# A change to a kernel

A Trainium2 kernel in raw Bass. Each change is traced through the code before it is run; then its result is given, and at the end why.

## The inputs

From the reference program:

~~~python
D_MODEL = 1024
BATCH = 1
SEQ = 512
DEPTH = 1
GRID_W = 64
CTX_LEN = 256
M_HEADS = 8
M_QK_DIM = 64
M_V_DIM = 128
M_QK = M_HEADS * M_QK_DIM
M_V = M_HEADS * M_V_DIM
M_CHUNK = 64
H_HEADS = 8
H_K_DIM = 128
H_V_DIM = 128
H_K = H_HEADS * H_K_DIM
H_V = H_HEADS * H_V_DIM
H_CHUNK = 16
FFN_HIDDEN = 2816
N_MOD = 9
EPS = 1e-6
PROJ_SIZES = (M_QK, M_QK, M_V, M_V, 2 * M_HEADS, 2 * M_HEADS,
              H_K, 2 * H_K, H_V, H_V, D_MODEL, D_MODEL)
ATTN_HEADS = 8
KV_HEADS = 2
HEAD_DIM = 64
Q_PER_KV = ATTN_HEADS // KV_HEADS
ATTN_WIDTH = ATTN_HEADS * HEAD_DIM
KV_WIDTH = KV_HEADS * HEAD_DIM
SSM_WIDTH = D_MODEL - ATTN_WIDTH
SSM_GROUP = 16
SSM_GROUPS = SSM_WIDTH // SSM_GROUP
SSM_STATE = 64
CMP_BLOCK = 32
CMP_STRIDE = 16
CMP_HIDDEN = 256
SEL_BLOCK = 64
SEL_TOPN = 16
WINDOW = 512
Q_BLOCK = 128
FORCE_SCORE = 1.0e4
ROPE_THETA = 10000.0
FFN_DIM = 2816
CONV_WIDTH = 3
NORM_EPS = 1e-6
IN_WIDTH = ATTN_WIDTH + 6 * KV_WIDTH + 3 * ATTN_HEADS + SSM_WIDTH
def setup_inputs(seed=0):
    out = dict(first_inputs(seed))
    for name, value in second_inputs(seed + 1).items():
        if name != "x":
            out[name + "_2"] = value
    return out
def setup_inputs(seed=0):
    import zlib
    import numpy as np
    out = dict(_drawn_inputs(seed))
    spreads = {}
    factors = {'lam_re_2': 200.0,
     'lam_im_2': 32.24,
     'log_step_2': 38.008,
     'b_re_2': 36.68,
     'b_im_2': 38.072,
     'c_re_2': 37.624,
     'c_im_2': 37.152}
    for name, (base, spread) in spreads.items():
        noise = np.random.default_rng([zlib.crc32(name.encode()), seed]).standard_normal(out[name].shape)
        drawn = base * np.exp(spread * noise) if base else spread * noise
        out[name] = jnp.asarray(drawn.astype(out[name].dtype))
    for name, factor in factors.items():
        out[name] = (out[name] * factor).astype(out[name].dtype)
    return out
~~~

## The kernel

This version passes the check below. Parts that the changes do not touch are left out, as marked.

~~~python
import math
from contextlib import ExitStack
import numpy as np
import concourse.bass as bass
from concourse import mybir
F32 = mybir.dt.float32
FR = mybir.dt.float32r
U8 = mybir.dt.uint8
ALU = mybir.AluOpType
ACT = mybir.ActivationFunctionType
AX = mybir.AxisListType
D = 1024
KT = 8
TL = 512
TC = 256
# ... lines 16 to 60 left out
def shape_constants():
# ... lines 62 to 74 left out
    half = 32
# ... lines 76 to 105 left out
def tiles(w, width):
# ... lines 107 to 127 left out
    out["ada"] = tiles(f["ada_w"][0][:, 0:2048], 256)
# ... lines 129 to 186 left out
    vec = {
        "cc": np.stack([f["c"][0].reshape(8, 128).T, f["c_ctx"].reshape(8, 128).T], 2).reshape(128, 16),
        "c2": cols(f["c_2"][0]),
        "ada_b": cols(f["ada_b"][0]), "ada2_b": cols(f["b_ada_2"][0]),
        "g_ffn1": cols(f["ffn1_norm"][0]), "g_mix": cols(f["mix_norm"][0]),
        "g_ffn2": cols(f["ffn2_norm"][0]), "g_fin": cols(f["final_norm"]),
# ... lines 193 to 215 left out
    def of(self, *event):
        self.n += self.by
        if self.value.setdefault(event, self.n) != self.n:
            raise ValueError(f"{event} happens twice")
        return self.sem, self.by
    def at(self, *event):
        return self, self.value.get(event, 0)
# ... lines 223 to 230 left out
    def wait_ge(self, signal, value):
        if self.counting:
            return
        if value <= 0:
            raise ValueError(f"no such event of {signal.value}")
        if self.met.get(id(signal), 0) < value:
            self.met[id(signal)] = value
            self.e.wait_ge(signal.sem, value)
class Ring:
    def __init__(self, bufs):
        self.bufs, self.of = list(bufs), {}
        self.rewind()
    def rewind(self):
        self.free = [(i, ()) for i in range(len(self.bufs))]
    def take(self, w, *key):
        i, events = self.free.pop(0)
        for signal, *event in events:
            w.wait_ge(*signal.at(*event))
        self.of[key] = i
        return self.bufs[i]
    def give(self, key, *events):
        self.free.append((self.of[key], events))
    def __call__(self, *key):
        return self.bufs[self.of.get(key, 0)]
def mm(e, out, l, r, st, sp):
    return e.matmul(out, l, r, start=st, stop=sp)
class Ffn:
    def __init__(self, name, win, wout, groups, xs, hid, **more):
        self.name, self.groups, self.xs, self.hid = name, groups, xs, hid
        self.win, self.wout = win, wout
        self.tiles = []
# ... lines 262 to 266 left out
        self.more = more
def program(nc, dr, out_dram):
    ctx = ExitStack()
    with ctx:
        build(nc, dr, out_dram, ctx)
def build(nc, dr, out_dram, ctx):
    signals, rings = [], []
    def sig(name, by=1):
        signals.append(Signal(ctx.enter_context(nc.semaphore(name)), by))
        return signals[-1]
# ... lines 277 to 281 left out
    held = []
    count = [0]
    def al(name, n, dt=F32):
        c = nc.sbuf_tensor(f"{name}{count[0]}", [128, n], dt)
        count[0] += 1
        t = c.__enter__()
        held.append(c)
        return t[:, :]
    def back_to(level):
        while len(held) > level:
            held.pop().__exit__(None, None, None)
# ... lines 293 to 296 left out
    def rows(ap, k):
        return ap.rearrange("p (k t) -> p k t", k=k)
# ... lines 299 to 314 left out
    def vec(n):
        o, c = VOFF[n]
        return VECS[:, o:o + c]
# ... lines 318 to 320 left out
    ident, ones = cst("ident"), cst("ones")
# ... lines 322 to 324 left out
    mod, mod2 = sm(144), sm(48)
    modv = mod.rearrange("p (f c) -> p f c", c=2)
    cs, cs2 = sm(16), sm(8)
    csv = cs.rearrange("p (k c) -> p k c", c=2)
    a1l, a1c, aml, amc, a2l, b1a, b2a = [sm(8) for _ in range(7)]
# ... lines 330 to 337 left out
    def m1(i, c=0):
        return modv[:, 8 * i:8 * i + 8, c]
    def m2(i):
        return mod2[:, 8 * i:8 * i + 8]
    XC = al("xc", KT * TC)
    xcv = rows(XC, KT)
    after_x = len(held)
    CB = [al("cb", 1024) for _ in range(2)]
    JUNK = al("junk", 1024)
    s5t = {n: JUNK[:, 32 * i:32 * i + 32] for i, n in
           enumerate(("st", "mag", "p2", "k", "are", "aim", "den", "nr", "t1", "t2"))}
    after_stats = len(held)
    al("other", 4 * 2048)
    Q1X = [al("q", TL) for _ in range(KT)]
    al("other", KT * TL)
    Q1C = [al("q", TC) for _ in range(KT)]
    back_to(after_stats)
# ... lines 355 to 363 stand in the diff
        r = al(name + "r", n, FR)
        back_to(len(held) - 1)
        return r, al(name, n)
    X1H, X1L = al("x1h", KT * TL, FR), None
    X1L, XMF = twice("x1l", KT * TL)
    x1h, x1l, xmf = rows(X1H, KT), rows(X1L, KT), rows(XMF, KT)
    after_x1 = len(held)
    C1H, C1L = al("c1h", KT * TC, FR), al("c1l", KT * TC, FR)
    c1h, c1l = rows(C1H, KT), rows(C1L, KT)
    after_c1 = len(held)
    VB = [al("v", 6 * 256).rearrange("p (i c) -> p i c", i=6) for _ in range(2)]
    after_v = len(held)
# ... lines 376 to 517 left out
    back_to(base)
# ... lines 519 to 521 left out
    back_to(0)
    banks = ring([p[:, :] for p in PS])
    slots = ring([WR[:, SLOT * i:SLOT * i + SLOT] for i in range(NSLOT)])
    landed = [sig(f"w{i}", 16) for i in range(NSLOT)]
    ld, xld, cld = sig("ld", 16), sig("xld", 16), sig("cld", 16)
    ldc, ldc2 = sig("ldc", 16), sig("ldc2", 16)
    setup = sig("setup")
# ... lines 529 to 535 stand in the diff
    upP, dnP = sig("ffn_up"), sig("ffn_down")
    siluA, gateV, gateP = sig("ffn_silu"), sig("ffn_gate"), sig("ffn_gate_pool")
    hidA, hidP = sig("ffn_hid_hi"), sig("ffn_hid_lo")
    accV = sig("ffn_acc")
    convA, convV = sig("conv_act"), sig("conv_dve")
    cgV, cgA = sig("s5_const_dve"), sig("s5_const_act")
    def weight(key):
        i = slots.of.get((key,), 0)
        return slots.bufs[i][:, 0:key[2]], landed[i].at(key)
    def load(e, w, key, *done):
        ap = slots.take(w, key)
# ... lines 547 to 563 stand in the diff
        e.dma_start(ap[:, 0:896], dr["m8"]).then_inc(*landed[slots.of[(m,)]].of(m))
        slots.give((m,), (m8P, "m8"))
    def pool_start(e, w):
        ap, there = weight(("m8", 0, 896))
        w.wait_ge(*there)
# ... lines 569 to 571 left out
    def act_square(e, w, name, src, T, k, sq, gain=1.0):
        e.activation(sq[k], src[:, k, :], ACT.Square, scale=gain).then_inc(*statA.of(name, k))
    def dve_square(e, w, name, T, k, sq):
        if k:
            w.wait_ge(*statA.at(name, 0))
            w.wait_ge(*statA.at(name, k))
            if k >= 2:
                w.wait_ge(*statV.at(name, k - 1))
            e.tensor_tensor(sq[0], sq[0], sq[k], ALU.add).then_inc(*statV.of(name, k))
    def pe_squares(e, w, name, T, n_k, sq, free=None):
        b = banks.take(w, name)
        w.wait_ge(*statV.at(name, n_k - 2))
        mm(e, b[:, 0:T], ones128, sq[0], True, False)
        w.wait_ge(*statA.at(name, n_k - 1))
        mm(e, b[:, 0:T], ones128, sq[n_k - 1], False, True).then_inc(*statP.of(name))
        banks.give((name,), free or (statA, name, "ln"))
    def act_rsqrt(e, w, name, src, T, width, rs):
        e.activation(rs[:, 0:T], src[:, 0:T], ACT.Ln, scale=1.0 / width, bias=eps).then_inc(*statA.of(name, "ln"))
        w.wait_ge(*statA.at(name, "ln"))
        e.activation(rs[:, 0:T], rs[:, 0:T], ACT.Exp, scale=-0.5).then_inc(*statA.of(name, "exp"))
    def act_stat(e, w, name, src, T, n_k, width, sq, rs, bank):
        for k in range(n_k):
# ... lines 594 to 603 stand in the diff
        e.activation(cs2, vec("c2"), ACT.Silu).then_inc(*smallA.of("cs2"))
        e.activation(s5t["st"], vec("lstep"), ACT.Exp).then_inc(*cgA.of("st"))
        w.wait_ge(*setup.at("lb_sub1"))
        e.activation(e0, e0, ACT.Exp).then_inc(*smallA.of("e0"))
        e.activation(e1, e1, ACT.Exp).then_inc(*smallA.of("e1"))
        w.wait_ge(*cgV.at("lre"))
        e.activation(s5t["mag"], s5c["ls"], ACT.Exp).then_inc(*cgA.of("mag"))
        e.activation(s5c["mag8"], s5c["ls"], ACT.Exp, scale=float(CH)).then_inc(*cgA.of("mag8"))
        w.wait_ge(*cgV.at("p2"))
        e.activation(s5t["are"], s5t["p2"], ACT.Sin, scale=TWO_PI).then_inc(*cgA.of("cos"))
        e.activation(s5t["aim"], s5c["ph"], ACT.Sin, scale=TWO_PI).then_inc(*cgA.of("sin"))
        logs(e)
        w.wait_ge(*setup.at("eps"))
# ... lines 617 to 656 stand in the diff
        e.tensor_scalar(dst, v, 0.5, None, ALU.mult).then_inc(*setup.of(name))
    def dve_s5_const(e, w):
        lre, lim, c = vec("lam_re"), vec("lam_im"), {**s5t, **s5c}
        tt = e.tensor_tensor
        w.wait_ge(*cgA.at("st"))
# ... lines 662 to 666 left out
        e.tensor_scalar(c["k"], c["ph"], MAGIC, MAGIC, ALU.add, ALU.subtract).then_inc(*cgV.of("round"))
        w.wait_ge(*cgV.at("round"))
        tt(c["ph"], c["ph"], c["k"], ALU.subtract).then_inc(*cgV.of("ph"))
# ... lines 670 to 672 left out
        e.tensor_scalar(c["k"], c["p2"], MAGIC, MAGIC, ALU.add, ALU.subtract).then_inc(*cgV.of("round2"))
        w.wait_ge(*cgV.at("round2"))
        tt(c["p2"], c["p2"], c["k"], ALU.subtract).then_inc(*cgV.of("p2"))
# ... lines 676 to 696 left out
        tt(c["t1"], c["t1"], c["t2"], ALU.subtract).then_inc(*cgV.of("im"))
# ... lines 698 to 701 left out
        e.tensor_scalar(c["k"], c["ph8"], MAGIC, MAGIC, ALU.add, ALU.subtract).then_inc(*cgV.of("round8"))
        w.wait_ge(*cgV.at("round8"))
        tt(c["ph8"], c["ph8"], c["k"], ALU.subtract).then_inc(*cgV.of("all"))
    def dve_start(e, w):
        w.wait_ge(*ld.at("vec"))
        e.memset(eps, EPS).then_inc(*setup.of("eps"))
        e.tensor_tensor(mx, lbl[:, :, 0, :], lbl[:, :, 1, :], ALU.max).then_inc(*setup.of("lb_max"))
        w.wait_ge(*setup.at("lb_max"))
        e.tensor_tensor(e0, lbl[:, :, 0, :], mx, ALU.subtract).then_inc(*setup.of("lb_sub0"))
        e.tensor_tensor(e1, lbl[:, :, 1, :], mx, ALU.subtract).then_inc(*setup.of("lb_sub1"))
        w.wait_ge(*smallA.at("e1"))
        w.wait_ge(*setup.at("lb_sub1"))
        e.tensor_tensor(mx, e0, e1, ALU.add).then_inc(*setup.of("lb_sum"))
        w.wait_ge(*setup.at("lb_sum"))
        e.reciprocal(mx, mx).then_inc(*setup.of("lb_inv"))
        w.wait_ge(*setup.at("lb_inv"))
        e.tensor_tensor(lb, e0, mx, ALU.mult).then_inc(*setup.of("lb"))
        w.wait_ge(*setup.at("lb"))
        e.tensor_scalar(olb, lb, -1.0, 1.0, ALU.mult, ALU.add).then_inc(*setup.of("olb"))
# ... lines 721 to 735 stand in the diff
    cbL, cbA = [sig(f"cb{i}", 16) for i in range(2)], sig("cb_act")
    def dve_mv(e, w, n):
        if n >= len(MV):
            return
        name, u, nv = MV[n]
        ap, there = weight((name, u, 2048))
        w.wait_ge(*cbA.at("c2" if n >= MV_2 else "c"))
        w.wait_ge(*there)
        for j in range(2):
            wv = ap[:, 1024 * j:1024 * j + 1024]
# ... lines 746 to 753 left out
    def dve_mv_first(e, w):
        w.wait_ge(*mvV.at(3, 1, 1))
        e.tensor_tensor(modv[:, 16:24, :], modv[:, 16:24, :],
                        vec("ada_b")[:, 16:24].unsqueeze(2).to_broadcast([128, 8, 2]), ALU.add).then_inc(*setup.of("mod_1"))
        w.wait_ge(*setup.at("mod_1"))
        half(e, w, "h1l", m1(2), h1l)
        half(e, w, "h1c", m1(2, 1), h1c)
    def dve_mv_end(e, w):
        w.wait_ge(*mvV.at(len(MV) - 1, 1, 0))
        e.tensor_tensor(modv[:, 24:72, 0], modv[:, 24:72, 0], vec("ada_b")[:, 24:72], ALU.add).then_inc(*setup.of("mod_l"))
        e.tensor_tensor(modv[:, 24:40, 1], modv[:, 24:40, 1], vec("ada_b")[:, 24:40], ALU.add).then_inc(*setup.of("mod_c"))
        e.tensor_tensor(mod2, mod2, vec("ada2_b"), ALU.add).then_inc(*setup.of("mod2"))
        w.wait_ge(*setup.at("mod2"))
# ... lines 767 to 772 left out
    def split_hi(e, w, key, half_):
        ap, there = weight(key)
        hi, lo = half_.take(w, key)
        w.wait_ge(*there)
        e.activation(hi[:, 0:key[2]], ap, ACT.Copy).then_inc(*hiA.of(key))
    def split_lo(e, w, key, half_):
        ap, there = weight(key)
        hi, lo = half_(key)
        w.wait_ge(*hiA.at(key))
        e.tensor_tensor(lo[:, 0:key[2]], ap, hi[:, 0:key[2]].bitcast(F32), ALU.subtract).then_inc(*loV.of(key))
    def split_hi1(e, w, key, high):
        ap, there = weight(key)
        hi = high.take(w, key)
        w.wait_ge(*there)
        e.activation(hi[:, 0:key[2]], ap, ACT.Copy).then_inc(*hiA.of(key))
# ... lines 788 to 790 left out
    def split_lo1(e, w, key, high):
        ap, there = weight(key)
        w.wait_ge(*hiA.at(key))
        e.tensor_tensor(below(key), ap, high(key)[:, 0:key[2]].bitcast(F32), ALU.subtract).then_inc(*loV.of(key))
    def both_parts(w, key, high):
        w.wait_ge(*loV.at(key))
        return rows(high(key)[:, 0:key[2]], KT), rows(below(key), KT)
    def pe_turned3(e, o, xh, xl, wh, wl, k, t, first, last):
        mm(e, o, xh[:, k, t], wh[:, k, :], first, False)
        mm(e, o, xh[:, k, t], wl[:, k, :], False, False)
        return mm(e, o, xl[:, k, t], wh[:, k, :], False, last)
    def pe_group3(e, o, wh, wl, c, xh, xl, k, first, last):
        mm(e, o, wh[:, k, c], xh[:, k, :], first, False)
        mm(e, o, wh[:, k, c], xl[:, k, :], False, False)
# ... lines 805 to 828 stand in the diff
    def ffn_calls(F):
        out, c = [], 0
        for kind, *_ in F.tiles:
            n = 2 if kind == "in" else 1
            out.append(list(range(c, c + n)))
            c += n
        return out
    def act_then(e, w, F, q):
        for m in (2 * q, 2 * q + 1):
            for x, name, src, T, sq, gain, free in F.more["then"]:
                w.wait_ge(*accV.at(F.name, len(F.groups) - 1, m, x))
                act_square(e, w, name, src, T, m, sq, 1.0 if gain is None else gain[:, m:m + 1])
    def dve_then(e, w, F, m):
        for x, name, src, T, sq, gain, free in F.more["then"]:
            dve_square(e, w, name, T, m, sq)
    def pe_then(e, w, F):
        for x, name, src, T, sq, gain, free in F.more["then"]:
            pe_squares(e, w, name, T, KT, sq, free)
# ... lines 847 to 854 stand in the diff
        for i in range(len(keys)):
            if i + 2 < len(keys):
                load(e, w, keys[i + 2], (loV, keys[i + 2]))
            if F.more.get("tables") and F.tiles[i][0] == "in":
                sp_tables(e, w, F.tiles[i][3])
            if F.more.get("mv"):
# ... lines 861 to 867 left out
    def act_ffn(e, w, F):
        hh_, hl_ = F.hid
        for i, (kind, n, q, j, key) in enumerate(F.tiles):
            if 2 <= i + 1 < len(F.tiles):
                split_hi(e, w, F.tiles[i + 1][4], F.more["half"])
# ... lines 873 to 884 left out
            for x, (xh, xl, T) in enumerate(F.xs):
                if F.more["gate"] == "swiglu":
                    w.wait_ge(*upP.at(F.name, j, 0, x))
# ... lines 888 to 891 left out
                else:
                    cw, cb = F.more["conv"]
                    zb, ub = F.more["bufs"]
                    for y in range(2):
# ... lines 896 to 898 left out
                        w.wait_ge(*upP.at(F.name, j, y, x))
                        b = banks(F.name, j, y, x)[:, 0:T]
                        e.activation(z, b, ACT.Copy).then_inc(*convA.of(j, y, "z"))
# ... lines 902 to 910 left out
                if n:
                    w.wait_ge(*dnP.at(F.name, n - 1, 7, len(F.xs) - 1))
                e.activation(hh_[:, q, o:o + T], s[:, 0:T], ACT.Copy).then_inc(*hidA.of(F.name, j, x))
# ... lines 914 to 929 left out
    def dve_ffn(e, w, F):
# ... lines 931 to 938 left out
        for i, (kind, n, q, j, key) in enumerate(F.tiles):
            if 2 <= i + 1 < len(F.tiles):
                split_lo(e, w, F.tiles[i + 1][4], F.more["half"])
            if kind == "in":
                for c in calls[i]:
                    step(c)
                for x, (xh, xl, T) in enumerate(F.xs):
                    if F.more["gate"] == "swiglu":
                        s = F.more["sil"](F.name, j, x)[:, 0:T]
                        w.wait_ge(*siluA.at(F.name, j, x))
                        w.wait_ge(*upP.at(F.name, j, 1, x))
# ... lines 950 to 966 left out
            else:
# ... lines 968 to 973 left out
                for m in (2 * q, 2 * q + 1):
# ... lines 975 to 979 left out
                    for x, (xh, xl, T) in enumerate(F.xs):
                        dst, g = F.more["into"][x]
                        if F.more.get("mv"):
                            w.wait_ge(*setup.at("h1c"))
# ... lines 984 to 991 left out
    def pool_ffn(e, w, F):
        hh_, hl_ = F.hid
        for kind, n, q, j, key in F.tiles:
# ... lines 995 to 997 left out
            for x, (xh, xl, T) in enumerate(F.xs):
# ... lines 999 to 1007 left out
                e.tensor_tensor(hl_[:, q, o:o + T], s, hh_[:, q, o:o + T].bitcast(F32),
                                ALU.subtract).then_inc(*hidP.of(F.name, j, x))
                o += T
    def pe_ffn(e, w, F):
        hh_, hl_ = F.hid
        def free(name, j, y, x):
            if F.more["gate"] == "swiglu":
                banks.give(name, (siluA, F.name, j, x) if y == 0 else (gateV, F.name, j, x))
            else:
                banks.give(name, (convA, j, y, "u"))
        def first_out(n, nk, wh, wl):
            bounds = [(0, TL), (TL, TC)]
            for y in range(2):
                for x in range(len(F.xs)):
                    banks.take(w, F.name, n, "dn", y, x)
            for ks in (range(nk - 1), (nk - 1,)):
                for y in range(2):
                    c = slice(128 * y, 128 * y + 128)
                    for x in range(len(F.xs)):
                        o, T = bounds[x]
                        b = banks(F.name, n, "dn", y, x)[:, 0:T]
                        for k in ks:
                            w.wait_ge(*hidP.at(F.name, sum(F.groups[:n]) + k, x))
                            m = pe_group3(e, b, wh, wl, c, hh_[:, :, o:o + T], hl_[:, :, o:o + T], k, k == 0, k == nk - 1)
# ... lines 1032 to 1041 stand in the diff
                w.wait_ge(*nlV.at(F.more["norm"][x], k))
                for y in range(2):
                    m = pe_group3(e, banks(F.name, j, y, x)[:, 0:T], wh, wl, slice(128 * y, 128 * y + 128), xh, xl, k,
                                  k == 0, k == KT - 1)
                    if k == KT - 1:
                        m.then_inc(*upP.of(F.name, j, y, x))
            for y in range(2):
                free((F.name, j, y, x), j, y, x)
        for i, (kind, n, q, j, key) in enumerate(F.tiles):
            nk = KT if kind == "in" else j
            hi, lo = F.more["half"](key)
            wh, wl = rows(hi[:, 0:key[2]], nk), rows(lo[:, 0:key[2]], nk)
            if i:
                w.wait_ge(*loV.at(key))
            if kind == "out" and q == 0:
                first_out(n, j, wh, wl)
                continue
            for y in range(2):
# ... lines 1060 to 1066 stand in the diff
                            m = pe_group3(e, b, wh, wl, c, xh, xl, k, k == 0, k == nk - 1)
                        m.then_inc(*upP.of(F.name, j, y, x))
                        free(name, j, y, x)
                    elif kind == "out":
                        name = (F.name, n, "dn", 2 * q + y, x)
                        b = banks.take(w, *name)[:, 0:T]
                        for k in range(nk):
                            w.wait_ge(*hidP.at(F.name, sum(F.groups[:n]) + k, x))
                            m = pe_group3(e, b, wh, wl, c, hh_[:, :, o:o + T], hl_[:, :, o:o + T], k, k == 0, k == nk - 1)
# ... lines 1076 to 1078 left out
            if kind == "in" and F.more.get("tables"):
                pe_tables(e, w, j)
        pe_then(e, w, F)
    MV_TILE = 12
    sil1 = ring(f1_tmp)
    F1 = Ffn("f1", "f1i", "f1o", GR1, [(*f1_x, TL), (*f1_c, TC)], f1_hid, gate="swiglu", half=f1_half, sil=sil1,
             into=[(xv, h1l), (xcv, h1c)], norm=("x", "c"), mv=True,
             then=[(0, "mx", xv, TL, Q1X, None, None), (1, "mc", xcv, TC, Q1C, None, None)])
# ... lines 1087 to 1098 stand in the diff
            e.activation(v, v, ACT.Silu).then_inc(*cbA.of("c" if v is CB[1] else "first"))
# ... lines 1100 to 1110 stand in the diff
        pe_ffn(e, w, F1)
    nmV, pmV = sig("mixnorm_dve"), sig("perm_dve")
    pmA, pmG = sig("perm_act"), sig("mixnorm_pool")
    saveL, rowsL, backL = sig("x_saved", 16), sig("xm_saved", 16), sig("x_back", 16)
    rowsB = sig("xm_back", 16)
# ... lines 1116 to 1118 left out
    def dve_norm(e, w, name, src, n_k, gain, rs, dst, done):
        w.wait_ge(*statA.at(name, "exp"))
        for k in range(n_k):
            e.scalar_tensor_tensor(out=dst[:, k, :], in0=src[:, k, :], scalar=gain[:, k:k + 1], in1=rs, op0=ALU.mult,
# ... lines 1123 to 1126 left out
    def act_mix(e, w):
        w.wait_ge(*statP.at("mx"))
        act_rsqrt(e, w, "mx", banks("mx"), TL, D, mn[2])
        w.wait_ge(*statP.at("mc"))
        act_rsqrt(e, w, "mc", banks("mc"), TC, D, mn[3])
        for k in range(KT):
            src, dst = columns(xms, x1h, k)
            w.wait_ge(*nmV.at("mx", k))
            e.activation(dst, src, ACT.Identity, bias=m1(3)[:, k:k + 1]).then_inc(*pmA.of(k))
# ... lines 1136 to 1142 left out
    def dve_mix(e, w):
        w.wait_ge(*end1[0].at(*end1[1:]))
        w.wait_ge(*setup.at("h2l"))
        w.wait_ge(*statA.at("mx", "exp"))
        for k in range(KT + 1):
# ... lines 1148 to 1150 left out
            if k:
                src, hi = columns(xms, x1h, k - 1)
                w.wait_ge(*pmA.at(k - 1))
                e.scalar_tensor_tensor(out=columns(xms, x1l, k - 1)[1], in0=src, scalar=m1(3)[:, k - 1:k],
                                       in1=hi.bitcast(F32), op0=ALU.add, op1=ALU.subtract).then_inc(*pmV.of(k - 1))
# ... lines 1156 to 1159 left out
    def hgrn_items():
        out = [("fill", 0, 0), ("split", value_key(0, 0))] + [("fill", 0, p) for p in (1, 3, 4, 6, 7, 8, 2, 5)]
        out += [("gates", 0), ("fill", 0, 9), ("split", ("whf", 1, 2048)), ("logs", 0)] + [("v", 0, i) for i in range(6)] + [("prep", 0, n) for n in range(LEAD)]
        for h in range(8):
            for i in range(14):
# ... lines 1165 to 1180 left out
                out += [("drain", n) for n in {(7, 6): [0], (7, 8): [1], (7, 10): [2], (7, 12): [3]}.get((h, i), [])]
# ... lines 1182 to 1213 left out
    def sp_hgrn(e, w):
        def get(name, i):
            key = (name, i, 2048)
            get_key(key)
# ... lines 1218 to 1220 left out
        for key in HGK:
# ... lines 1222 to 1224 left out
        w.wait_ge(*nlV.at("mc", KT - 1))
# ... lines 1226 to 1265 left out
    def pool_hgrn(e, w):
        w.wait_ge(*nlV.at("mc", KT - 1))
        w.wait_ge(*saveL.at("x"))
        for item, *a in HG:
            if item == "prep":
# ... lines 1271 to 1277 left out
                for j in range(2):
# ... lines 1279 to 1283 left out
                    e.tensor_tensor(rq[:, :, qh, :], b4[:, :, qh, :], mid, ALU.subtract).then_inc(*rG.of(h, n, "q", j))
                    e.tensor_tensor(rk[:, :, kh, :], mid, b4[:, :, kh, :], ALU.subtract).then_inc(*rG.of(h, n, "k", j))
            elif item == "state" and a[2] == 0:
# ... lines 1287 to 1295 left out
                e.tensor_tensor(sv4, bv[:, :, last:last + 1].to_broadcast([128, 4, 128]), bv,
                                ALU.subtract).then_inc(*sG.of(h, j, "l"))
# ... lines 1298 to 1392 left out
    def dve_hgrn(e, w):
        for item, *a in HG:
# ... lines 1395 to 1430 left out
            elif item == "prep":
# ... lines 1432 to 1435 left out
                E = EB[N % 4]
# ... lines 1437 to 1501 left out
    def pe_hgrn(e, w):
        def square(o, l, r, c, st=True, sp=True):
            return mm(e, o[:, 128 * c:128 * c + 128], l, r, st, sp)
        def first():
            ways = [FILL[p] for p in (1, 4, 7, 9)]
            parts = {n: both_parts(w, (n, 0, 2048), hg_hi) for n in ("whf", "whqg")}
# ... lines 1508 to 1518 left out
        for item, *a in HG:
            if item == "fill":
# ... lines 1521 to 1527 left out
                xh, xl, T = (x1h, x1l, 512) if which == "l" else (c1h, c1l, 256)
# ... lines 1529 to 1538 left out
            elif item == "v":
                u, i = a
                wh, wl = both_parts(w, value_key(u, i), hg_hi)
                xh, xl, c = (x1h, x1l, 128 * i) if i < 4 else (c1h, c1l, 128 * (i - 4))
# ... lines 1543 to 1547 left out
            elif item == "early":
# ... lines 1549 to 1551 left out
                xh, xl, T, c = (c1h, c1l, 256, 0) if n == 1 else (x1h, x1l, 512, 0 if n < 2 else 128 * (n % 2))
# ... lines 1553 to 1560 left out
            elif item == "prod":
                h, n = a
                E = EB[(7 * h + n) % 4]
# ... lines 1564 to 1674 left out
        for o, T in ((0, 512), (512, 256)):
# ... lines 1676 to 1742 left out
    def pe_mlstm(e, w):
        for o in (0, 512):
            banks.give(("gate", o), (gtV, "G", o))
        for u in range(4):
            wh, wl = both_parts(w, ("wmv", u, 2048), hg_hi)
            for i in (4, 5, 0, 1, 2, 3):
                xh, xl, c = (x1h, x1l, 128 * i) if i < 4 else (c1h, c1l, 128 * (i - 4))
# ... lines 1750 to 1800 left out
    UNIT = [(n // 2, n % 2) for n in range(16)]
# ... lines 1802 to 1806 left out
    def spans(n):
        out, o = [], 0
        for i in range(4):
            lo, hi = (128 * i, 512) if UNIT[n][1] == 0 else (0, 128 * i + 128)
# ... lines 1811 to 1828 left out
    def act_scan(e, w):
        w.wait_ge(*mlV.at("uC"))
        for item, n in ML:
# ... lines 1832 to 1847 left out
            elif item == "out":
                for hf in range(2):
# ... lines 1850 to 1852 left out
                    for t in range(2):
                        e.activation(ITB[hf][:, 129 * t:129 * t + 129], banks("e", n, hf)[:, 129 * t:129 * t + 129], ACT.Copy,
                                     scale=wCv[:, 2 * hf + t, col:col + 1]).then_inc(*itA.of(n, hf, t))
    def last_exp(n, i):
        o, lo, hi = spans(n)[i]
# ... lines 1858 to 1917 left out
    def pe_scan(e, w):
        w.wait_ge(*mlV.at("C", 1, 3, 1))
        for item, n in ML[2:]:
# ... lines 1921 to 1931 left out
            elif item == "out":
                a, sp = AB[n % 3], spans(n)
                w.wait_ge(*wtV.at(n, 3))
                for hf in range(2):
                    b = banks.take(w, "i", n, hf)
                    for t in range(2):
                        T = 2 * hf + t
                        ss = list(range(0, T + 1) if j == 0 else range(T, 4))
                        for i in ss:
                            o, lo, hi = sp[i]
# ... lines 1942 to 1965 left out
        for i, key in enumerate(MGK):
# ... lines 1967 to 1983 left out
        for T in range(4):
# ... lines 1985 to 1988 left out
        e.activation(ssq, ssq, ACT.Ln, scale=1.0 / 128, bias=eps).then_inc(*rnA.of("ln"))
        w.wait_ge(*rnA.at("ln"))
        e.activation(ssq, ssq, ACT.Exp, scale=-0.5).then_inc(*rnA.of("exp"))
        for u, key in enumerate(WO):
# ... lines 1993 to 2006 left out
        for m, key in enumerate(WG_):
# ... lines 2008 to 2023 left out
        for u, key in enumerate(WM):
# ... lines 2025 to 2047 left out
        for T in range(4):
# ... lines 2049 to 2053 left out
        for T in range(4):
# ... lines 2055 to 2057 left out
        for u, key in enumerate(WO):
# ... lines 2059 to 2071 left out
        for m, key in enumerate(WG_):
# ... lines 2073 to 2084 left out
        for u, key in enumerate(WM):
# ... lines 2086 to 2103 left out
    def pe_merge(e, w):
        def branch(m_, y, wh, wl):
            name, xh, xl = (("hm", hmh, hml), ("hh", hhh, hhl))[y]
# ... lines 2107 to 2119 left out
        for u, key in enumerate(WO):
# ... lines 2121 to 2132 left out
        for m_, key in enumerate(WG_):
# ... lines 2134 to 2143 left out
        for u, key in enumerate(WM):
            wh, wl = both_parts(w, key, mg_hi)
            two = [banks.take(w, "wmo", 2 * u + y) for y in range(2)]
# ... lines 2147 to 2209 left out
    def dve_tables(e, w, j):
# ... lines 2211 to 2233 left out
        wv = SB5[jt % 2]
# ... lines 2235 to 2322 left out
    F2 = Ffn("f2", "f2i", "f2o", GR2, [(*f2_x, TL)], f2_hid, gate="swiglu", half=f2_half, sil=sil2, into=[(xv, h2l)],
             norm=("n2",), tables=True,
# ... lines 2325 to 2360 left out
        for key in B2K[0:3]:
# ... lines 2362 to 2364 left out
        for key in B2K[3:6]:
# ... lines 2366 to 2372 left out
        for key in B2K[6:]:
# ... lines 2374 to 2380 left out
    def stacked(r, h):
        what, i = ROPE[r]
        z = q8r[:, 2 * i + h, :] if what == "q" else ka[:, i, h, :]
        E, O = slice(64 * h, 64 * h + 64), slice(64 - 64 * h, 128 - 64 * h)
        return E, z[E], z[O]
    ROPE = [("q", i) for i in range(4)] + [("k", 0), ("k", 1), ("c", 0)]
    def act_proj(e, w):
        def first_parts(r):
            w.wait_ge(*rpV.at(r, "add"))
            for h in range(2):
                E, hi, lo = stacked(r, h)
                e.activation(hi, roped(r)[1][E, :], ACT.Copy).then_inc(*hqA.of(r, h))
        for r, name in enumerate(ROPE):
# ... lines 2394 to 2398 left out
            e.activation(roped(r)[0], banks("pr", *name), ACT.Copy,
                         scale=-0.125 if name[0] == "q" else 1.0).then_inc(*rpA.of(r))
# ... lines 2401 to 2432 left out
    def dve_proj(e, w):
        w.wait_ge(*c2L.at("c2"))
        for r, (what, i) in enumerate(ROPE):
# ... lines 2436 to 2440 left out
            if what == "c":
                dsts = []
                for h in range(2):
                    E = slice(64 * h, 64 * h + 64)
# ... lines 2445 to 2448 left out
            else:
                e.tensor_tensor(x1, x1, x2_, ALU.add).then_inc(*rpV.of(r, "add"))
                for h in range(2):
                    E, hi, lo = stacked(r, h)
# ... lines 2453 to 2458 left out
        for h in range(2):
            E = slice(64 * h, 64 * h + 64)
# ... lines 2461 to 2469 left out
        for key in B2K[6:8]:
# ... lines 2471 to 2498 left out
    def pe_b2(e, w):
        def parts(key, nk=KT):
            hi, lo = b2_half(key)
# ... lines 2502 to 2544 left out
        for y in range(2):
            two = [banks.take(w, "ch", y, m_) for m_ in range(2)]
            w.wait_ge(*cpV.at("r", y, 14))
            w.wait_ge(*cpA.at("r", y, 15))
            for i in range(2):
                ap, there = weight(("c1" + "kv"[y], i, 2048))
                wv = rows(ap, 8)
# ... lines 2552 to 2849 left out
    def pe_att(e, w):
# ... lines 2851 to 2853 left out
        for item, n, *more in B2:
# ... lines 2855 to 2918 left out
            elif item == "in":
# ... lines 2920 to 2922 left out
                for name, wv in (("P", WP), ("Q", WQ)):
                    b = banks.take(w, name, n)
                    for g in range(8):
                        two = slice(g, min(g + 2, 8))
# ... lines 2927 to 2931 left out
            elif item == "sum":
# ... lines 2933 to 2937 left out
                for g in range(8):
                    two = slice(g, min(g + 2, 8))
# ... lines 2940 to 2977 left out
        for key in WO2[0:2]:
# ... lines 2979 to 3004 left out
        for key in WO2[0:2]:
# ... lines 3006 to 3024 left out
    def pe_glu(e, w):
        w.wait_ge(*glA.at("gelu", 3))
        for m_ in range(4):
            ap, there = weight(("wglu", m_ // 2, 1024))
            wv = rows(ap, 4)
# ... lines 3030 to 3066 left out
    F3 = Ffn("f3", "f3i", "f3o", GR2, [(*f3_x, TL)], f3_hid, gate="conv", half=f3_half, conv=(cw, vec("conv_b")),
             bufs=(ring(ZB), ring(UB)), into=[(xv, m2(5))],
             norm=("n3",), then=[(0, "out", xv, TL, Q3, None, None)])
# ... lines 3070 to 3180 left out
~~~

## The check

Each version is built for the chip and then run in the instruction-level simulator with its race detector on. The run must end, and the outputs must be finite and agree with the reference within bounds. A version can fail by a data race, a semaphore race, a deadlock, NaN or inf, wrong values, a read of memory that it has not written, or a refusal by the build. The simulator fills memory that was never written with NaN and refuses most reads of bytes that still belong to an earlier tile.

## Change 1, to the kernel above

~~~diff
--- before.py
+++ after.py
@@ -355,9 +355,8 @@
     f1_half = halves_of()
     f1_x, f1_c = pair("xs", KT, TL), pair("xs", KT, TC)
     f1_tmp = [al("t", 512) for _ in range(3)]
-    ROWS = al("rows", 2048)
     RSL, RSC = al("rs", 512), al("rs", 256)
-    back_to(len(held) - 3)
+    back_to(len(held) - 2)
     f1_hid = pair("h", max(GR1), 768)
     back_to(after_x)
     def twice(name, n):
@@ -529,7 +528,7 @@
     smallA = sig("small_act")
     m8P = sig("m8_pool")
     statA, statV, statP = sig("stat_act"), sig("stat_dve"), sig("stat_pe")
-    rowP, rowA = sig("row_pe"), sig("row_act")
+    rowP = sig("mod_columns")
     mvV = sig("mv_dve")
     hiA, loV = sig("wsplit_hi"), sig("wsplit_lo")
     nuV, nhA, nlV = sig("norm_u"), sig("norm_hi"), sig("norm_lo")
@@ -547,17 +546,23 @@
         e.dma_start(ap[:, 0:key[2]], dr[key[0]][key[1]][:, 0:key[2]]).then_inc(*landed[slots.of[(key,)]].of(key))
         slots.give((key,), *done)
     def sp_start(e, w):
+        def unit(u):
+            load(e, w, ("ada", u, 2048), (rowP, u))
+        def tile(key):
+            load(e, w, key, (loV, key))
         e.dma_start(VECS, dr["vec"]).then_inc(*ld.of("vec"))
-        for u in range(2):
-            load(e, w, ("ada", u, 2048), (rowP, u))
+        unit(0)
         o = COFF["rmF"][0]
         e.dma_start(CSTS[:, 0:o], dr["cst"][:, 0:o]).then_inc(*ldc.of("cst"))
         e.dma_start(X, dr["x"]).then_inc(*xld.of("x"))
-        for u in range(2, 4):
-            load(e, w, ("ada", u, 2048), (rowP, u))
+        unit(4)
+        tile(f1_first[0])
         e.dma_start(XC, dr["ctx"]).then_inc(*cld.of("ctx"))
-        for u in range(4, 8):
-            load(e, w, ("ada", u, 2048), (rowP, u))
+        unit(1)
+        unit(5)
+        tile(f1_first[1])
+        for u in (2, 6, 3, 7):
+            unit(u)
         e.dma_start(CSTS[:, o:NCST], dr["cst"][:, o:NCST]).then_inc(*ldc2.of("masks"))
         m = ("m8", 0, 896)
         ap = slots.take(w, m)
@@ -594,10 +599,6 @@
             act_square(e, w, name, src, T, k, sq)
         w.wait_ge(*statP.at(name))
         act_rsqrt(e, w, name, bank, T, width, rs)
-    def act_rows(e, w, *units):
-        for u in units:
-            w.wait_ge(*rowP.at(u))
-            e.activation(ROWS[0:2, 256 * u:256 * u + 256], banks("row", u)[0:2, 0:256], ACT.Copy).then_inc(*rowA.of(u))
     def act_start(e, w):
         w.wait_ge(*ld.at("vec"))
         e.activation(cs, vec("cc"), ACT.Silu).then_inc(*smallA.of("cs"))
@@ -617,40 +618,27 @@
         w.wait_ge(*xld.at("x"))
         for k in range(KT):
             act_square(e, w, "x", xv, TL, k, Q1X)
-        act_rows(e, w, 0, 1)
         w.wait_ge(*statP.at("x"))
         act_rsqrt(e, w, "x", banks("x"), TL, D, RSL)
-        w.wait_ge(*cld.at("ctx"))
-        for k in range(KT):
-            act_square(e, w, "c", xcv, TC, k, Q1C)
-        act_rows(e, w, 2, 3)
-        w.wait_ge(*statP.at("c"))
-        act_rsqrt(e, w, "c", banks("c"), TC, D, RSC)
-        act_rows(e, w, 4, 5, 6, 7)
-    def pe_rows(e, w, *units):
-        for u in units:
-            ap, there = weight(("ada", u, 2048))
-            wv = rows(ap, KT)
-            b = banks.take(w, "row", u)
-            w.wait_ge(*there)
+    def pe_columns(e, w, p, scale):
+        u = p + 4 * scale
+        ap, there = weight(("ada", u, 2048))
+        wv = rows(ap, KT)
+        b = banks("mod", p) if scale else banks.take(w, "mod", p)
+        w.wait_ge(*there)
+        for j in range(2):
+            c = 4 * scale + 2 * j
             for k in range(KT):
-                m = mm(e, b[0:2, 0:256], csv[:, k, :], wv[:, k, :], k == 0, k == KT - 1)
-            m.then_inc(*rowP.of(u))
-            banks.give(("row", u), (rowA, u))
+                m = mm(e, b[:, c:c + 2], wv[:, k, 128 * j:128 * j + 128], csv[:, k, :], k == 0, k == KT - 1)
+        m.then_inc(*rowP.of(u))
+        if scale:
+            banks.give(("mod", p), (setup, "mod_scale", p))
     def pe_start(e, w):
         w.wait_ge(*smallA.at("cs"))
-        pe_rows(e, w, 0, 1)
+        pe_columns(e, w, 0, 0)
         w.wait_ge(*ldc.at("cst"))
         pe_squares(e, w, "x", TL, KT, Q1X)
-        pe_rows(e, w, 2, 3)
-        pe_squares(e, w, "c", TC, KT, Q1C)
-        pe_rows(e, w, 4, 5, 6, 7)
-        b = banks.take(w, "rowT")
-        w.wait_ge(*rowA.at(7))
-        for f in range(16):
-            m = e.transpose(b[:, 2 * f:2 * f + 2], ROWS[0:2, 128 * f:128 * f + 128], ident[0:2, 0:2])
-        m.then_inc(*rowP.of("T"))
-        banks.give(("rowT",), (setup, "mod"))
+        pe_columns(e, w, 0, 1)
     def amp(e, w, name, g, sc, dst):
         e.scalar_tensor_tensor(out=dst, in0=sc, scalar=1.0, in1=g, op0=ALU.add, op1=ALU.mult).then_inc(*setup.of(name))
     def half(e, w, name, v, dst):
@@ -721,15 +709,18 @@
         dve_s5_const(e, w)
         for k in range(KT - 1):
             dve_square(e, w, "x", TL, k, Q1X)
-        for k in range(KT - 1):
-            dve_square(e, w, "c", TC, k, Q1C)
-        split_lo(e, w, f1_first[0], f1_half)
-        w.wait_ge(*rowP.at("T"))
-        e.tensor_tensor(modv[:, 0:16, :], banks("rowT")[:, 0:32].rearrange("p (f c) -> p f c", c=2),
-                        vec("ada_b")[:, 0:16].unsqueeze(2).to_broadcast([128, 16, 2]), ALU.add).then_inc(*setup.of("mod"))
-        w.wait_ge(*setup.at("mod"))
-        amp(e, w, "a1l", vec("g_ffn1"), m1(1), a1l)
-        amp(e, w, "a1c", vec("g_ffn1"), m1(1, 1), a1c)
+    def dve_columns(e, w, p):
+        w.wait_ge(*rowP.at(p + 4))
+        for scale, name in enumerate(("mod_shift", "mod_scale")):
+            f = 8 * scale + 2 * p
+            e.tensor_tensor(modv[:, f:f + 2, :], banks("mod", p)[:, 4 * scale:4 * scale + 4].rearrange("p (f c) -> p f c", c=2),
+                            vec("ada_b")[:, f:f + 2].unsqueeze(2).to_broadcast([128, 2, 2]),
+                            ALU.add).then_inc(*setup.of(name, p))
+        two = slice(2 * p, 2 * p + 2)
+        w.wait_ge(*setup.at("mod_scale", p))
+        amp(e, w, ("a1l", p), vec("g_ffn1")[:, two], m1(1)[:, two], a1l[:, two])
+        amp(e, w, ("a1c", p), vec("g_ffn1")[:, two], m1(1, 1)[:, two], a1c[:, two])
+        w.wait_ge(*setup.at(("a1c", p)))
     MV = [("adat", u, 2 if u < 20 else 1) for u in range(8, 36)]
     MV += [("adat2", u, 1) for u in range(24)]
     MV_CTX, MV_2 = 11, 28
@@ -805,24 +796,35 @@
         return mm(e, o, wl[:, k, c], xh[:, k, :], False, last)
     def norm_seq(parts):
         return [(p, k) for p in parts for k in range(KT)]
-    def dve_norm3(e, w, parts, ybuf):
-        seq = norm_seq(parts)
+    def dve_norm3(e, w, parts, ybuf, seq=None, ahead=None):
+        seq = seq or norm_seq(parts)
+        def scaled(i):
+            (name, src, T, gain, shift, rs, hi, lo), k = seq[i]
+            if i >= 3:
+                w.wait_ge(*nlV.at(seq[i - 3][0][0], seq[i - 3][1]))
+            w.wait_ge(*statA.at(name, "exp"))
+            e.scalar_tensor_tensor(out=ybuf[i % 3][:, 0:T], in0=src[:, k, :], scalar=gain[:, k:k + 1], in1=rs[:, 0:T],
+                                   op0=ALU.mult, op1=ALU.mult).then_inc(*nuV.of(name, k))
+        def low(i):
+            (name, src, T, gain, shift, rs, hi, lo), k = seq[i]
+            w.wait_ge(*nhA.at(name, k))
+            e.scalar_tensor_tensor(out=lo[:, k, :], in0=ybuf[i % 3][:, 0:T], scalar=shift[:, k:k + 1],
+                                   in1=hi[:, k, :].bitcast(F32), op0=ALU.add,
+                                   op1=ALU.subtract).then_inc(*nlV.of(name, k))
         for i in range(len(seq) + 1):
+            first = bool(ahead) and i % 4 == 0
+            if i and first:
+                low(i - 1)
+            if ahead and i < len(seq):
+                ahead(i)
             if i < len(seq):
-                (name, src, T, gain, shift, rs, hi, lo), k = seq[i]
-                if i >= 3:
-                    w.wait_ge(*nlV.at(seq[i - 3][0][0], seq[i - 3][1]))
-                w.wait_ge(*statA.at(name, "exp"))
-                e.scalar_tensor_tensor(out=ybuf[i % 3][:, 0:T], in0=src[:, k, :], scalar=gain[:, k:k + 1], in1=rs[:, 0:T],
-                                       op0=ALU.mult, op1=ALU.mult).then_inc(*nuV.of(name, k))
-            if i:
-                (name, src, T, gain, shift, rs, hi, lo), k = seq[i - 1]
-                w.wait_ge(*nhA.at(name, k))
-                e.scalar_tensor_tensor(out=lo[:, k, :], in0=ybuf[(i - 1) % 3][:, 0:T], scalar=shift[:, k:k + 1],
-                                       in1=hi[:, k, :].bitcast(F32), op0=ALU.add,
-                                       op1=ALU.subtract).then_inc(*nlV.of(name, k))
-    def act_norm3(e, w, parts, ybuf):
-        for i, ((name, src, T, gain, shift, rs, hi, lo), k) in enumerate(norm_seq(parts)):
+                scaled(i)
+            if i and not first:
+                low(i - 1)
+    def act_norm3(e, w, parts, ybuf, seq=None, ahead=None):
+        for i, ((name, src, T, gain, shift, rs, hi, lo), k) in enumerate(seq or norm_seq(parts)):
+            if ahead:
+                ahead(i)
             w.wait_ge(*nuV.at(name, k))
             e.activation(hi[:, k, :], ybuf[i % 3][:, 0:T], ACT.Identity,
                          bias=shift[:, k:k + 1]).then_inc(*nhA.of(name, k))
@@ -847,8 +849,9 @@
     def sp_ffn(e, w, F, ready=()):
         keys = [t[4] for t in F.tiles]
         calls = ffn_calls(F)
-        for key in keys[0:2]:
-            load(e, w, key, (loV, key))
+        if not F.more.get("mv"):
+            for key in keys[0:2]:
+                load(e, w, key, (loV, key))
         if F.more.get("mv"):
             e.dma_start(CB[0], dr["crow"][:, 0:1024]).then_inc(*cbL[0].of("c"))
             e.dma_start(CB[1], dr["crow"][:, 1024:2048]).then_inc(*cbL[1].of("ctx"))
@@ -1032,10 +1035,43 @@
                         if ks == (nk - 1,):
                             m.then_inc(*dnP.of(F.name, n, y, x))
                             banks.give((F.name, n, "dn", y, x), (accV, F.name, n, y, x))
+        def first_steps():
+            def steps(j, x, ks):
+                key = F.tiles[j][4]
+                wh, wl = [rows(p, KT) for p in F.more["half"](key)]
+                xh, xl, T = F.xs[x]
+                for y in range(2):
+                    if ks[0] == 0:
+                        banks.take(w, F.name, j, y, x)
+                w.wait_ge(*loV.at(key))
+                for k in ks:
+                    w.wait_ge(*nlV.at(F.more["norm"][x], k))
+                    for y in range(2):
+                        m = pe_group3(e, banks(F.name, j, y, x)[:, 0:T], wh, wl, slice(128 * y, 128 * y + 128), xh, xl, k,
+                                      k == 0, k == KT - 1)
+                        if k == KT - 1:
+                            m.then_inc(*upP.of(F.name, j, y, x))
+                            free((F.name, j, y, x), j, y, x)
+            pe_squares(e, w, "c", TC, KT, Q1C)
+            steps(0, 0, (0, 1))
+            pe_columns(e, w, 1, 0)
+            pe_columns(e, w, 1, 1)
+            steps(0, 1, (0, 1))
+            steps(1, 0, (0, 1))
+            for p in (1, 2, 3):
+                if p < 3:
+                    pe_columns(e, w, p + 1, 0)
+                    pe_columns(e, w, p + 1, 1)
+                for j, x in ((0, 0), (0, 1), (1, 0)):
+                    steps(j, x, (2 * p, 2 * p + 1))
+        ahead = [(0, 0), (0, 1)]
+        if F.more.get("mv"):
+            ahead.append((1, 0))
+            first_steps()
         kind, n, q, j, key = F.tiles[0]
         wh, wl = [rows(p, KT) for p in F.more["half"](key)]
         w.wait_ge(*loV.at(key))
-        for x, (xh, xl, T) in enumerate(F.xs):
+        for x, (xh, xl, T) in enumerate(F.xs if not F.more.get("mv") else ()):
             for y in range(2):
                 banks.take(w, F.name, j, y, x)
             for k in range(KT):
@@ -1060,7 +1096,7 @@
                 c = slice(128 * y, 128 * y + 128)
                 o = 0
                 for x, (xh, xl, T) in enumerate(F.xs):
-                    if kind == "in" and i:
+                    if kind == "in" and (i, x) not in ahead:
                         name = (F.name, j, y, x)
                         b = banks.take(w, *name)[:, 0:T]
                         for k in range(nk):
@@ -1087,12 +1123,19 @@
     f1_parts = [("x", xv, TL, a1l, m1(0), RSL, *f1_x), ("c", xcv, TC, a1c, m1(0, 1), RSC, *f1_c)]
     f1_first = [t[4] for t in F1.tiles[0:2]]
     end1 = (accV, "f1", len(GR1) - 1, 7, 1)
+    f1_seq = [(f1_parts[x], 2 * p + k) for p in range(4) for x in range(2) for k in range(2)]
     def act_ffn1(e, w):
         split_hi(e, w, f1_first[0], f1_half)
-        act_norm3(e, w, f1_parts[0:1], f1_tmp)
-        split_hi(e, w, f1_first[1], f1_half)
-        w.wait_ge(*nlV.at("x", KT - 1))
-        act_norm3(e, w, f1_parts[1:2], f1_tmp)
+        w.wait_ge(*cld.at("ctx"))
+        for k in range(KT):
+            act_square(e, w, "c", xcv, TC, k, Q1C)
+        def ahead(i):
+            if i == 2:
+                w.wait_ge(*statP.at("c"))
+                act_rsqrt(e, w, "c", banks("c"), TC, D, RSC)
+            if i == 4:
+                split_hi(e, w, f1_first[1], f1_half)
+        act_norm3(e, w, f1_parts, f1_tmp, f1_seq, ahead)
         w.wait_ge(*cbL[0].at("c"))
         w.wait_ge(*cbL[1].at("ctx"))
         for v in CB:
@@ -1100,11 +1143,15 @@
         w.wait_ge(*nlV.at("c", KT - 1))
         act_ffn(e, w, F1)
     def dve_ffn1(e, w):
-        w.wait_ge(*setup.at("a1c"))
-        dve_norm3(e, w, f1_parts[0:1], f1_tmp)
-        split_lo(e, w, f1_first[1], f1_half)
-        w.wait_ge(*nlV.at("x", KT - 1))
-        dve_norm3(e, w, f1_parts[1:2], f1_tmp)
+        split_lo(e, w, f1_first[0], f1_half)
+        for k in range(KT - 1):
+            dve_square(e, w, "c", TC, k, Q1C)
+        def ahead(i):
+            if i % 4 == 0:
+                dve_columns(e, w, i // 4)
+            if i == 5:
+                split_lo(e, w, f1_first[1], f1_half)
+        dve_norm3(e, w, f1_parts, f1_tmp, f1_seq, ahead)
         w.wait_ge(*nlV.at("c", KT - 1))
         dve_ffn(e, w, F1)
     def pe_ffn1(e, w):
~~~

### Trace

1. The hunks, in order.
- Allocation: `ROWS` goes; `RSL`, `RSC` now start where `f1_hid` starts.
- Signals: `rowA` goes, `rowP` stays.
- `sp_start`: new load order through `slots`, with the first two F1 tiles moved in.
- `act_rows` goes; the `"c"` statistic leaves `act_start`.
- `pe_columns` replaces `pe_rows` and the transposes; banks `("mod", p)`.
- `dve_columns` writes `modv`, `a1l`, `a1c` two features at a time; events on `setup`.
- `dve_norm3`, `act_norm3`: `seq` and `ahead` hooks over `ybuf`.
- `sp_ffn` skips two loads for F1.
- `first_steps` on PE: six accumulation banks held over all k.
- The main loop skips the pairs in `ahead`.
- `f1_seq`, `act_ffn1`, `dve_ffn1` are reordered.

2. Indices. Unit `u = p + 4 * scale` holds columns 256u to 256u+255, so features 2u+j = 8·scale+2p+j. PE writes columns `c = 4 * scale + 2 * j`, two wide (latent, context). DVE reads `4 * scale:4 * scale + 4` as (f c) into `modv[:, f:f + 2, :]` with `f = 8 * scale + 2 * p`. For p=0: f=0,1 and 8,9; p=3: f=6,7 and 14,15. All of 0 to 15 is covered once, with matching `ada_b` columns.

3. Operands. Stationary `wv[:, k, 128j:128j+128]` is [128,128], moving `csv[:, k, :]` is [128,2], output [128,2] fp32 in one bank. Each DVE add has one PSUM input. `smallA.at("cs")` still opens `pe_start`, and `ldc.at("cst")` still precedes the first `ones128` matmul.

4. Four groups share a `mod` bank, each starting with `k == 0`. Does a later start spoil an earlier sum? The Trainium skill, "PSUM — Partial Sum Buffer", states that a first matmul clears bits and not data, and that matmuls complete in program order. Each group of eight ends before the next begins, so the sums stay. DVE reads only after `rowP.at(p + 4)`, the last write; the bank returns on `(setup, "mod_scale", p)`, attached to the second read. No PE write overlaps a read.

5. Bank ring, with the 8 banks of PSUM (the `PS` lines are left out). mod0=0, x=1 (given), mod0 given, c=2 (given): free [3..7,1,0,2]. Steps (0,0) take 3,4; mod1 takes 5 and gives it; (0,1) take 6,7; (1,0) take 1 (waits `statA x ln`) and 0 (waits `mod_scale 0`). Free is [2,5]. mod2 takes 2 (waits `statA c ln`), mod3 takes 5 (waits `mod_scale 1`). At k=7 the six held banks are given. Tile 1, x=1 then takes 2 and 5, behind `mod_scale` 2 and 3. The list never empties.

6. Engine cycle, first trips. `f1_seq` is x0,x1,c0,c1,x2,x3,c2,c3,… ACT: `split_hi` t0, c squares. DVE: `split_lo` t0, c sums. PE: `pe_squares "c"`, which needs only those. DVE i=0: `dve_columns(0)` needs `rowP` 4, done in `pe_start`; scaled(0). i=1: scaled(1), low(0). i=2: scaled(2) waits `statA c exp`; ACT produces it in `ahead(2)` after hi x0, hi x1 and `statP c`, all reachable. low(1) follows and releases PE steps (0,0) k=0,1.

7. Middle trips. i=4 has `first` set: low(3), then `dve_columns(1)` waits `rowP` 5. PE reaches `pe_columns(1, ·)` right after steps (0,0), which needed only low(1). Steps (1,0) wait `loV` t1: DVE does it at `ahead(5)`, needing `hiA` t1 from ACT `ahead(4)`, which follows hi c1 and needs nothing later than scaled(3). i=8: `dve_columns(2)` waits `rowP` 6, issued after steps (1,0), now free. i=12 waits `rowP` 7, issued after the k=2,3 steps, which need lows 4 to 7, all emitted by i=8. Last trip i=16: `first` is true, low(15) runs, `ahead` and scaled are skipped. Every low is emitted exactly once. No cycle.

8. Weight slots. Load order: u0,u4,t0,u1,u5,t1,u2,u6,u3,u7,m8; load n waits for the release of load n−NSLOT. `NSLOT` is left out. The tightest case, 2: t0 waits `rowP` 0; `ctx` follows; u1 waits `rowP` 4 (needs x only); u5 waits `loV` t0; t1 waits `rowP` 1; u2 `rowP` 5; u6 `loV` t1; u3 `rowP` 2; u7 `rowP` 6; m8 `rowP` 3. Each release depends only on loads issued earlier, and more slots only loosen this. Each `landed[i]` has one DMA in flight. t0 and t1 load once, since `sp_ffn` skips them under `mv`. The `CB` loads come after m8 and ACT waits for them only after the norm.

9. Same-engine reads on DVE. The Trainium skill, "VectorE: DVE Perf Modes", warns that a scalar just written is read stale without a semaphore. `amp` follows `setup.at("mod_scale", p)`; scaled follows `setup.at(("a1c", p))`, whose count includes `a1l` and `mod_shift`. The tuple key is the same in `of(name)` and `at`. Seq entries 4p to 4p+3 use k=2p,2p+1, the columns just written. ACT reads `shift` after `nuV`, which comes after those waits.

10. `ybuf[i % 3]`. scaled(i) waits `nlV` of seq[i−3], whose low waited `nhA`, so both readers are done: i=3 waits x0, i=15 waits x6. The removed `nlV.at("x", KT - 1)` waits guarded the restart of i for the second part; one running index makes them unnecessary. Without `ahead`, `first` is false and the old order results.

11. Aliases. By the printed allocation, `Q1C` lies over `f1_c` and `Q1X` over `f1_x` (`pair` is left out). hi c0 is written after `nuV`, after `statA c exp`, after `statP c`, so all square reads have ended; lows come later still. `RSL`/`RSC` now lie under the first rows of `f1_hid`. Could a hidden write land while scaled still reads them? Both `act_ffn1` and `dve_ffn1` keep `nlV.at("c", KT - 1)`, which is seq 15, the last norm instruction; that wait also guards `f1_tmp` becoming `sil1`. Space only shrinks.

12. Main PE loop. i=0 issues nothing; i=1 issues x=1 only, with `nlV c` 7 already met in steps (0,1). `upP` events each occur once. For other FFNs `ahead` skips exactly tile 0, as `and i` did. That tiles 0 and 1 are "in" tiles with j=0,1 rests on lines left out, as does the give of `half`.

13. Removed events: `setup` "mod", "a1l", "a1c", `rowP` "T", `rowA`. No printed line still waits on them, and `ROWS` has no printed user. `xcv` reads keep `cld.at("ctx")` on ACT, and DVE inherits it through `statA`.

14. Weighing. No fault follows from the printed lines. The riskiest new access is the reuse of banks 2 and 5 while six banks accumulate, closed by `banks.give(("mod", p), (setup, "mod_scale", p))` and the `statA` "ln" release; next is `RSL` under `f1_hid`, closed by `nlV.at("c", KT - 1)`. The remaining risk sits in omitted lines. The version is expected to pass.

Verdict before the run: it passes the check (chance of passing: 85 in 100).

### Result

The version passed the check. It also gave the right result on a Trainium2 chip.

## Why change 1 passed

A near version deadlocked:

~~~text
DeadlockException: Deadlock detected!
simulate(): machine quiescent with 64 timeline(s) still parked — deadlock:
  core 0 I-3617: parked on SemWait { wait: SyncWait { sync_type: semaphore, id: 115, ant_name: Some("mod_columns"), wait_mode: sem_ge_imm, wait_value: Some(6), wait_reg: None }, receive_overhead_ns: 7 }
  core 0 I-74: parked on SemWait { wait: SyncWait { sync_type: semaphore, id: 115, ant_name: Some("mod_columns"), wait_mode: sem_ge_imm, wait_value: Some(5), wait_reg: None }, receive_overhead_ns: 0 }
[cut]
~~~

From that version to this one:

~~~diff
--- before.py
+++ after.py
@@ -799,20 +799,27 @@
     def dve_norm3(e, w, parts, ybuf, seq=None, ahead=None):
         seq = seq or norm_seq(parts)
+        def scaled(i):
+            (name, src, T, gain, shift, rs, hi, lo), k = seq[i]
+            if i >= 3:
+                w.wait_ge(*nlV.at(seq[i - 3][0][0], seq[i - 3][1]))
+            w.wait_ge(*statA.at(name, "exp"))
+            e.scalar_tensor_tensor(out=ybuf[i % 3][:, 0:T], in0=src[:, k, :], scalar=gain[:, k:k + 1], in1=rs[:, 0:T],
+                                   op0=ALU.mult, op1=ALU.mult).then_inc(*nuV.of(name, k))
+        def low(i):
+            (name, src, T, gain, shift, rs, hi, lo), k = seq[i]
+            w.wait_ge(*nhA.at(name, k))
+            e.scalar_tensor_tensor(out=lo[:, k, :], in0=ybuf[i % 3][:, 0:T], scalar=shift[:, k:k + 1],
+                                   in1=hi[:, k, :].bitcast(F32), op0=ALU.add,
+                                   op1=ALU.subtract).then_inc(*nlV.of(name, k))
         for i in range(len(seq) + 1):
+            first = bool(ahead) and i % 4 == 0
+            if i and first:
+                low(i - 1)
+            if ahead and i < len(seq):
+                ahead(i)
             if i < len(seq):
-                if ahead:
-                    ahead(i)
-                (name, src, T, gain, shift, rs, hi, lo), k = seq[i]
-                if i >= 3:
-                    w.wait_ge(*nlV.at(seq[i - 3][0][0], seq[i - 3][1]))
-                w.wait_ge(*statA.at(name, "exp"))
-                e.scalar_tensor_tensor(out=ybuf[i % 3][:, 0:T], in0=src[:, k, :], scalar=gain[:, k:k + 1], in1=rs[:, 0:T],
-                                       op0=ALU.mult, op1=ALU.mult).then_inc(*nuV.of(name, k))
-            if i:
-                (name, src, T, gain, shift, rs, hi, lo), k = seq[i - 1]
-                w.wait_ge(*nhA.at(name, k))
-                e.scalar_tensor_tensor(out=lo[:, k, :], in0=ybuf[(i - 1) % 3][:, 0:T], scalar=shift[:, k:k + 1],
-                                       in1=hi[:, k, :].bitcast(F32), op0=ALU.add,
-                                       op1=ALU.subtract).then_inc(*nlV.of(name, k))
+                scaled(i)
+            if i and not first:
+                low(i - 1)
     def act_norm3(e, w, parts, ybuf, seq=None, ahead=None):
         for i, ((name, src, T, gain, shift, rs, hi, lo), k) in enumerate(seq or norm_seq(parts)):
@@ -1053,9 +1060,9 @@
             steps(1, 0, (0, 1))
             for p in (1, 2, 3):
-                for j, x in ((0, 0), (0, 1), (1, 0)):
-                    steps(j, x, (2 * p, 2 * p + 1))
                 if p < 3:
                     pe_columns(e, w, p + 1, 0)
                     pe_columns(e, w, p + 1, 1)
+                for j, x in ((0, 0), (0, 1), (1, 0)):
+                    steps(j, x, (2 * p, 2 * p + 1))
         ahead = [(0, 0), (0, 1)]
         if F.more.get("mv"):
~~~

The weakest place is the mutual waiting of PE and DVE at `i == 8`. The rule comes from the code: an engine stopped at a `wait_ge` cannot issue what follows it, so that wait must not depend on its own later instructions.

`rowP` ("mod_columns") counts in PE order: units 0, 4, 1, 5, 2, 6 give values 1 to 6. Value 6 is unit 6, so I-3617 is likely `w.wait_ge(*rowP.at(p + 4))` in `dve_columns` for p=2. Value 5 is unit 2, so I-74 is likely a `slots.take` in `sp_start` (`NSLOT` is left out), stuck downstream.

In the near version DVE ran `ahead(8)` before the low part of seq 7, which gives `nlV` ("c", 3). PE waited for that event in `steps(j, x, (2 * p, 2 * p + 1))` at p=1, ahead of `pe_columns(e, w, p + 1, 0)`. Each engine held what the other needed.

This version cuts the cycle twice. `pe_columns(e, w, p + 1, 0)` and its twin now precede the steps, so unit 6 needs no low of k=2,3. And `if i and first: low(i - 1)` issues low(7) before the wait. By the code either cut alone suffices (not run). The chip run also gave the right result.

The trace in hindsight. The forecast was right. Step 7 decided it: it placed `rowP` 6 "after steps (1,0)" and `rowP` 7 after lows 4 to 7, the very cycle of the near version. Step 14 then ranked bank reuse as riskiest instead of this cycle.

One false phrase, step 8: `rowP` 4 "needs x only". It also needs `smallA.at("cs")`, `ldc.at("cst")` and units 0 and 4; all rest on loads issued earlier, so the conclusion stands.

Resting on left-out lines: step 5 (`PS`), step 8 (`NSLOT`), step 11 (`pair`), step 12 (tile kinds, the give of `half`), step 13 (unprinted waits). The pass settles these doubts.

To carry over. When a change interleaves two engines that feed each other in turns, take each new wait, find the producing instruction in the other engine's order, and check that every event needed before it is issued ahead of that wait, at each group boundary of the loop.
